# A change to a kernel

A Trainium2 kernel in raw Bass. Each change is traced through the code before it is run; then its result is given, and at the end why.

## The inputs

From the reference program:

~~~python
D_MODEL = 1024
BATCH = 1
SEQ = 128
DEPTH = 2
DEC_BATCH = 1
DEC_SEQ = 512
PAST_LEN = 128
GRID_W = 64
HY_W = D_MODEL // 2
HY_BANDS = 16
HY_FEAT = 1 + 2 * HY_BANDS
HY_HIDDEN = 64
SHORT_CONV = 3
SSM_W = D_MODEL // 2
SSM_HEAD_DIM = 64
SSM_HEADS = SSM_W // SSM_HEAD_DIM
SSM_GROUPS = 2
SSM_STATE = 64
SSM_CHUNK = 128
XBC_W = SSM_W + 2 * SSM_GROUPS * SSM_STATE
N_HEADS = 8
KV_HEADS = 2
HEAD_DIM = 64
Q_PER_KV = N_HEADS // KV_HEADS
ATT_W = N_HEADS * HEAD_DIM
KV_W = KV_HEADS * HEAD_DIM
WINDOW = 128
ATT_BLOCK = 128
BAND = ATT_BLOCK + 2 * WINDOW
ROPE_BASE = 10000.0
N_BRANCH = 3
FFN_HIDDEN = ((8 * D_MODEL + 3 * 256 - 1) // (3 * 256)) * 256
SPLIT_SIZES = (3 * HY_W, SSM_W, XBC_W, 2 * SSM_HEADS, ATT_W, KV_W, KV_W, N_BRANCH * D_MODEL)
SPLIT_IDX = tuple(int(s) for s in np.cumsum(SPLIT_SIZES)[:-1])
N_IN = sum(SPLIT_SIZES)
EPS = 1e-6
kernel_name = 'hybrid_dit_prefix_hyena_ssd_swa_step'
F32 = jnp.float32
~~~

The reference program's inputs, by name, type and shape:

~~~text
x_prompt: float32 [1, 128, 1024]
x_sample: float32 [1, 512, 1024]
c: float32 [1, 1024]
cache_k: float32 [1, 2, 128, 2, 64]
cache_v: float32 [1, 2, 128, 2, 64]
state_ssm: float32 [1, 2, 2, 8, 64, 64]
c_ctx: float32 [1024]
ada_w: float32 [2, 1024, 6144]
ada_b: float32 [2, 6144]
norm_mix_pre: float32 [2, 1024]
norm_mix_post: float32 [2, 1024]
norm_ffn_pre: float32 [2, 1024]
norm_ffn_post: float32 [2, 1024]
w_in: float32 [2, 1024, 6672]
hy_conv_w: float32 [2, 3, 1536]
hy_conv_b: float32 [2, 1536]
hy_w1: float32 [2, 33, 64]
hy_b1: float32 [2, 64]
hy_freq1: float32 [2, 64]
hy_w2: float32 [2, 64, 64]
hy_b2: float32 [2, 64]
hy_freq2: float32 [2, 64]
hy_w3: float32 [2, 64, 2048]
hy_decay: float32 [2, 2048]
hy_bias: float32 [2, 2, 512]
ssm_conv_w: float32 [2, 3, 768]
ssm_conv_b: float32 [2, 768]
ssm_a_log: float32 [2, 2, 8]
ssm_dt_bias: float32 [2, 2, 8]
ssm_d: float32 [2, 2, 8]
ssm_norm: float32 [2, 512]
attn_sink: float32 [2, 8]
hy_proj: float32 [2, 512, 1024]
ssm_proj: float32 [2, 512, 1024]
attn_proj: float32 [2, 512, 1024]
w_out: float32 [2, 1024, 1024]
ffn_w_gate: float32 [2, 1024, 2816]
ffn_w_up: float32 [2, 1024, 2816]
ffn_w_down: float32 [2, 2816, 1024]
~~~

## The kernel

This version passes the check below. Parts that the changes do not touch are left out, as marked.

~~~python
from contextlib import ExitStack
import numpy as np
import concourse.bass as bass
from concourse import mybir
ALU = mybir.AluOpType
ACT = mybir.ActivationFunctionType
F32 = mybir.dt.float32
F32R = mybir.dt.float32r
P = 128
D = 1024
DEPTH = 2
LP, LS = 128, 512
T = LP + LS
NT = T // P
# ... lines 15 to 20 left out
HEADS, HD = 8, 64
# ... lines 22 to 27 left out
IN_HY, IN_Z, IN_XBC, IN_DT, IN_Q, IN_K, IN_V, IN_G = 0, 1536, 2048, 2816, 2832, 3344, 3472, 3600
N_IN = 6672
QT = 2
# ... lines 31 to 36 left out
RING_SIZE = (RAW + 2 * PARTS) * WB
ADA_WB = 2 * WB
FPARTS = ((0, 6), (6, 6), (12, 6), (18, 4))
LAST = len(FPARTS) - 1
# ... lines 41 to 47 stand in the diff
               ("cos_odd_t", LS), ("sin_even_t", LS), ("sin_odd_t", LS)):
    CONST[_n] = (_at, _w)
    _at += _w
N_CONST = CONST["cos_even"][0]
N_FIRST = CONST["t_le_i"][0]
N_DFT = _at - N_CONST
LH = LS // 2
def latents_by_parity(a):
    return np.concatenate([a[..., 0::2], a[..., 1::2]], -1)
def constant_tables():
    c = np.zeros((P, N_CONST + N_DFT), np.float64)
    def put(name, a):
        at, w = CONST[name]
        c[:a.shape[0], at:at + w] = a.reshape(a.shape[0], -1)
    p, f = np.arange(P)[:, None], np.arange(P)[None]
    put("ident", (p == f) * 1.0)
    put("ones", np.ones((P, P)))
    put("t_le_i", (p <= f) * 1.0)
# ... lines 66 to 71 stand in the diff
            rot[m + 16, m] = -1.0
        else:
            rot[m - 16, m] = 1.0
    put("rotate", rot)
    nq = HD // 4
    inv = 10000.0 ** (-np.arange(nq) / nq)
    tok = np.arange(LS)
    pos = np.stack([tok // GRID_W, tok % GRID_W])
    ang = np.zeros((P, LS))
    for m in range(P):
        ang[m] = pos[(m % HD) // 32] * np.float32(inv[m % 16])
    put("cos", np.cos(ang))
    put("sin", np.sin(ang))
    before = np.where(f >= p, 0.0, NEG)
    after = np.where(f <= p, 0.0, NEG)
# ... lines 87 to 121 left out
for _n, _w in (("mix_pre", 8), ("mix_post", 8), ("ffn_pre", 8), ("ffn_post", 8), ("hy_w", 36), ("hy_b", 12),
               ("ssm_w", 18), ("ssm_b", 6), ("ssm_norm", 4)):
# ... lines 124 to 129 left out
        self.known, self.named, self.count, self.layer = known, {}, 0, 0
# ... lines 131 to 143 left out
def build(nc, A, O, known):
    tiles = ExitStack()
    with tiles:
        def sb(name, cols, rows=P):
# ... lines 148 to 151 left out
        def K(name, a=0, b=None, rows=P):
            at, w = CONST[name]
            if at >= N_CONST:
                return arena[0:rows, DFT_AT + at - N_CONST + a:DFT_AT + at - N_CONST + (w if b is None else b)]
            return const[0:rows, at + a:at + (w if b is None else b)]
# ... lines 157 to 174 left out
        dt_bias = sb("dt_bias", 16)
        neg_a = sb("neg_a", 16)
        dskip2 = sb("dskip2", 16)
        dskip = sb("dskip", 4)
        sinks = sb("sinks", 8)
        DFT_AT = 20760
        arena, arena_parts = sb_and_parts("arena", DFT_AT + (KD + 1) * T)
        ps = tiles.enter_context(nc.psum_tensor("ps", [P, 4 * 1024], F32))
        tensor_done, vector_done = sem("tensor_done"), sem("vector_done")
# ... lines 184 to 191 left out
        Tn, Vc, Sc, Gp = (Steps(known.get(e, {})) for e in "TVSG")
        def slot(s):
            return ps[:, 1024 * s:1024 * s + 1024]
        def tokens(s):
            return ps[:, 1024 * s + 512 - T // 2:1024 * s + 512 + T // 2]
# ... lines 197 to 207 left out
def programs(nc, A, O, env):
    K, tiled, xT, hT, ring, pcols, bcols, modTs = (
        env[n] for n in ("K", "tiled", "xT", "hT", "ring", "pcols", "bcols", "modTs"))
    scale_pres, gain_posts, condT, dt_bias, neg_a = (
        env[n] for n in ("scale_pres", "gain_posts", "condT", "dt_bias", "neg_a"))
    dskip2, dskip, sinks, arena, slot, tokens = (env[n] for n in ("dskip2", "dskip", "sinks", "arena", "slot", "tokens"))
    tensor_done, vector_done, scalar_done, pool_done = (env[n] for n in ("tensor_done", "vector_done", "scalar_done", "pool_done"))
# ... lines 215 to 223 left out
    Tn, Vc, Sc, Gp = (env[n] for n in ("Tn", "Vc", "Sc", "Gp"))
# ... lines 225 to 235 left out
    xbc = tiled(arena, 2560, 6)
    BT, CT = xbc[:, 4, :], xbc[:, 5, :]
    x_tok = arena[:, 6400:6400 + NT * 512].rearrange("p (c n) -> p c n", c=NT)
    B_tok = arena[:, 8960:8960 + T].rearrange("p (c n) -> p c n", c=NT)
    at = 8960 + T
    dts = arena[:, at:at + 80].rearrange("p (c m) -> p c m", c=NT)
    dA = arena[:, at + 80:at + 160].rearrange("p (c m) -> p c m", c=NT)
    w_end = arena[:, at + 160:at + 240].rearrange("p (r c h) -> p r c h", r=2, c=NT)
# ... lines 244 to 249 left out
    xdt = [[arena[:, at:at + 512], arena[:, at + 512:at + 1024]],
           [H_end.rearrange("p r n -> p (r n)"), ring[:, SSD_AT + 2560:SSD_AT + 3072]]]
    xw_at = at + 1024
    xw = [arena[:, at + 1024:at + 1536], arena[:, at + 1536:at + 2048]]
# ... lines 254 to 260 stand in the diff
    C_dec = [arena[:, a:a + 1024].rearrange("p (r n) -> p r n", r=2) for a in (at, xw_at)]
    E_acc = C_dec
    end_rows = arena[0:64, at:at + 1024]
    G_tri = [a.rearrange("p (r g n) -> p r g n", r=2, g=2)
             for a in (arena[:, at + 1024:at + 1536], ring[:, SSD_AT + 2048:SSD_AT + 2560])]
    at += 1536
    xskip = xbc[:, 0:4, :]
# ... lines 268 to 277 left out
    FILT_AT = RAW * WB
    hid2 = ring[:, FILT_AT:FILT_AT + T]
    w3 = [ring[:, FILT_AT + T + 1024 * i:FILT_AT + T + 1024 * i + 512] for i in range(2)]
    decay = [ring[:, FILT_AT + T + 1024 * i:FILT_AT + T + 1024 * (i + 1)].rearrange("p (r n) -> p r n", r=2) for i in (2, 3)]
    arg_2 = arena[:, 15360:15360 + T]
# ... lines 283 to 335 left out
    def layer_blocks(l):
        def w_in_block(name, kind, lo, cols=QT * P):
            block_of((l,) + name, kind, KD, cols, k_major(A["w_in"][l], lo, cols))
        def ada_block(owner, j):
            ada_order.append((owner, j))
# ... lines 341 to 349 stand in the diff
            w_in_block(("hy", j), "whole", IN_HY + QT * P * j)
        for j in range(2):
            block_of((l, "q", j), "q", KD, QT * P, j)
        w_in_block(("kv",), "parts", IN_K)
        for j in IN_ATTENTION:
            ada_block(l, j)
        for b in range(3):
            for oq in range(4):
                w_in_block(("gate", oq, b), "parts", IN_G + D * b + QT * P * oq)
# ... lines 359 to 400 left out
    def raw_view(n):
        _, _, k, cols, _ = blocks[n]
# ... lines 403 to 409 left out
    def part_view(m, low):
        _, _, k, cols, _ = blocks[split_blocks[m]]
# ... lines 412 to 418 left out
    def weights(pe, *key):
        landed(pe, index[key])
        return raw_view(index[key])
# ... lines 422 to 425 left out
    def weight_parts(pe, *name):
        return weight_parts_of(pe, (Tn.layer,) + name)
    def split_hi(sc, m):
# ... lines 429 to 435 left out
        Sc(sc.copy(part_view(m, 0), raw_view(n)).then_inc(scalar_done, 1), "hi", m)
# ... lines 437 to 445 left out
    def take(pe, *name, reuse=None):
        key = Tn.key(*name[1:])
        s = order[0] if reuse is None else [u and u[1] for u in uses].index(reuse)
        if uses[s]:
            engine, old = uses[s]
            if engine == "V":
                pe.wait_ge(vector_done, Vc.at(old))
            else:
                pe.wait_ge(scalar_done, Sc.at(old))
        uses[s] = name[0], key
        order.remove(s)
        order.append(s)
        Tn.named[("slot",) + key] = s
        return s
    def w_used_of(key):
        Tn.mark("used", index[key])
    def w_used(*name):
        w_used_of((Tn.layer,) + name)
    def used(*name):
        return Tn.known.get(("slot",) + Tn.key(*name), 0)
    HALVES = ((0, T // 2), (T // 2, T))
# ... lines 467 to 472 left out
    def dense_half(pe, dst, w, at, rhs, half, after=None):
        (w_hi, w_lo), (x_hi, x_lo) = w, rhs
        lo, hi = HALVES[half]
# ... lines 476 to 485 left out
        lo, hi = HALVES[half]
# ... lines 487 to 495 left out
    def dense_parts(pe, s, w, o, rhs, cols=P, after=None):
        (w_hi, w_lo), (x_hi, x_lo) = w, rhs
        n = len(x_hi)
        for k in range(n):
            if after:
                after(k)
            oc = slice(o * cols, (o + 1) * cols)
            for i, (a, x) in enumerate(((w_hi, x_hi), (w_hi, x_lo), (w_lo, x_hi))):
                for lo, hi in HALVES:
                    m = pe.matmul(tokens(s)[0:cols, lo:hi], a[:, k, oc], x[k][:, lo:hi],
                                  start=k == 0 and i == 0, stop=k == n - 1 and i == 2)
        return m
    def tile_list(t, n=KD):
        return [t[:, k, :] for k in range(n)]
    hk = tile_list(hT)
    h1 = (tile_list(h_hi), tile_list(h_lo[0]))
# ... lines 512 to 515 left out
        for lo, hi in HALVES:
# ... lines 517 to 521 left out
        Sc(sc.activation(lnvar, tokens(s), ACT.Ln, scale=1.0 / width, bias=K("eps")).then_inc(scalar_done, 1), "ln", name)
        sc.wait_ge(scalar_done, Sc["ln", name])
        Sc(sc.activation(rstd, lnvar, ACT.Exp, scale=-0.5).then_inc(scalar_done, 1), "rstd", name)
# ... lines 525 to 538 left out
        lo, hi = HALVES[half]
# ... lines 540 to 563 left out
        lo, hi = HALVES[half]
# ... lines 565 to 571 left out
        lo, hi = HALVES[half]
# ... lines 573 to 579 left out
        for lo, hi, c in SPANS[half]:
# ... lines 581 to 583 left out
        lo, hi = HALVES[half]
# ... lines 585 to 587 left out
        lo, hi = HALVES[half]
# ... lines 589 to 593 left out
        for lo, hi, c in SPANS[half]:
# ... lines 595 to 598 left out
        lo, hi = HALVES[half]
# ... lines 600 to 605 left out
        lo, hi = HALVES[half]
# ... lines 607 to 707 left out
    with nc.Block() as block:
        @block.tensor
        def _(pe):
# ... lines 711 to 729 left out
            def rows_turned(pe, owner):
# ... lines 731 to 735 left out
                Tn(pe.transpose(slot(s)[:, 560:564], hrow, K("ident", 0, 4, 4)).then_inc(tensor_done, 1), "pcol", owner)
# ... lines 737 to 753 left out
                    m = pe.transpose(token_tiles(s)[:, n * P:(n + 1) * P], xrows[:, n, k * P:(k + 1) * P], K("ident"))
# ... lines 755 to 757 left out
            Tn(pe.transpose(slot(s)[:, 0:16], crow, K("ident", 0, 16, 16)).then_inc(tensor_done, 1), "cond")
# ... lines 759 to 770 left out
            for l in range(DEPTH):
                at_layer(l)
                def hidden(n, lhs, rhs):
                    s = take(pe, "V", "arg", n)
                    for lo, hi in HALVES:
                        m = pe.matmul(tokens(s)[0:HID * n, lo:hi], lhs, rhs[:, lo:hi], start=True, stop=True)
                    Tn(m.then_inc(tensor_done, 1), "arg", n)
                opening_tensor(pe, 2 * l - 1)
                if l == 0:
# ... lines 780 to 786 stand in the diff
                    Tn(dense_parts(pe, s, w, o % QT, h1).then_inc(tensor_done, 1), "conv", "xbc", o)
                    if o % QT == QT - 1:
                        w_used("xbc", o // QT)
# ... lines 790 to 815 stand in the diff
                    pe.matmul(slot(s)[:, 40 * r:40 * r + 40].rearrange("p (c h) -> p c h", c=NT), K(tri),
                              dA[:, :, 8 * r:8 * r + 8], start=True, stop=True)
                dAg = dA.rearrange("p c (r g h) -> p c r g h", r=2, g=2)
                for g in range(2):
                    for r in range(2):
# ... lines 821 to 826 stand in the diff
                    for half in range(2):
                        m = pe.matmul(slot(s)[:, 512 * half:512 * half + 512], K(("t_gt_j", "t_lt_j")[r]),
                                      dA_tri[:, r, 512 * half:512 * half + 512], start=True, stop=True)
                    Tn(m.then_inc(tensor_done, 1), "seg", c, r)
                    if c >= 1:
                        s = take(pe, "S", "acc", c, r)
                        for g in range(2):
                            m = pe.matmul(slot(s)[64 * g:64 * g + 64, 0:512], K("ones", 0, 64),
                                          dA_tri[:, r, 512 * g:512 * g + 512], start=True, stop=True)
                        Tn(m.then_inc(tensor_done, 1), "acc", c, r)
                def scores_of(c):
# ... lines 838 to 841 left out
                    Tn(m.then_inc(tensor_done, 1), "G", c)
# ... lines 843 to 845 left out
                for i, (c, r) in enumerate(CHAIN):
# ... lines 847 to 850 left out
                    pe.wait_ge(vector_done, Vc["xw", c, r])
# ... lines 852 to 863 left out
                def outputs(c):
                    pe.wait_ge(vector_done, Vc["S", c, 1])
# ... lines 866 to 887 left out
                def filter_tile(i, c):
                    pe.wait_ge(w3_in, 64 * (l + 1))
                    pe.wait_ge(scalar_done, Sc["hid", 2])
# ... lines 891 to 896 left out
                def q_projection(o):
# ... lines 898 to 900 left out
                    Tn(dense(pe, s, w, o % QT, hk).then_inc(tensor_done, 1), "q", o)
# ... lines 902 to 937 left out
                    Tn(dense(pe, s, w, o % QT, hk).then_inc(tensor_done, 1), "conv", "hy", o)
                    if o % QT == QT - 1:
                        w_used("hy", o // QT)
                def turn(b, o):
                    pe.wait_ge(vector_done, Vc["conv4", "hy", 4 * b + o])
                    s = take(pe, "S", "turn", b, o)
                    raw = conv_raw[o % 2]
# ... lines 945 to 947 left out
                        m = pe.transpose(token_tiles(s)[:, c * P:(c + 1) * P], src, K("ident"))
# ... lines 949 to 1025 left out
                    m = pe.transpose(token_tiles(s)[:, c * P:(c + 1) * P], vT[:, c * P:(c + 1) * P], K("ident"))
# ... lines 1027 to 1030 left out
                Tn(pe.transpose(slot(s)[:, 512:640], kT[:, 0:P], K("ident")).then_inc(tensor_done, 1), "kcT")
# ... lines 1032 to 1101 left out
                for i, (f0, nf) in enumerate(FPARTS):
                    for j in range(max(1, f0 // QT), (f0 + nf) // QT):
                        for u, name in enumerate(("fgate", "fup")):
                            w = weight_parts(pe, "up", u, j)
                            for o in range(QT):
                                s = take(pe, "SV"[u], name, QT * j + o)
                                Tn(dense_parts(pe, s, w, o, h2).then_inc(tensor_done, 1), name, QT * j + o)
# ... lines 1109 to 1135 left out
        def _(dve):
# ... lines 1137 to 1141 left out
            def modulation(owner, lo, n, *name):
# ... lines 1143 to 1145 left out
                got = slot(used("mcol", *name))[:, 0:2 * n].rearrange("p (n c) -> p n c", c=2)
                Vc(dve.tensor_tensor(modTs[owner][:, lo:lo + n, :], got, b, ALU.add).then_inc(vector_done, 1), "mcol", *name)
# ... lines 1148 to 1178 left out
            for l in range(DEPTH):
# ... lines 1180 to 1185 left out
                for e in range(2):
                    half = slice(64 * e, 64 * e + 64)
                    Vc(dve.tensor_tensor(dskip[half, :], dskip2[half, e:8:2], dskip2[half, 8 + e:16:2], ALU.add)
                       .then_inc(vector_done, 1), "dskip")
                dve.wait_ge(scalar_done, Sc["exp_a"])
                Vc(dve.tensor_scalar(neg_a[:, :], neg_a[:, :], -1.0, None, ALU.mult).then_inc(vector_done, 1), "neg_a")
                def row(name, k, rows=1):
                    return pcol[:, ROWS[name][0] + k:ROWS[name][0] + k + rows]
                def arg(n):
                    dve.wait_ge(tensor_done, Tn["arg", n])
# ... lines 1196 to 1202 stand in the diff
                    pi = float(np.nextafter(np.float32(np.pi), np.float32(0)))
                    dve.wait_ge(vector_done, Vc.count)
                    Vc(dve.tensor_scalar(turns, h, float(np.float32(1 / TWO_PI)), big, ALU.mult, ALU.add).then_inc(vector_done, 1))
                    dve.wait_ge(vector_done, Vc.count)
                    Vc(dve.tensor_scalar(turns, turns, -big, None, ALU.add).then_inc(vector_done, 1))
                    for part_ in (hi, lo):
                        dve.wait_ge(vector_done, Vc.count)
                        Vc(dve.scalar_tensor_tensor(out=h, in0=turns, scalar=-part_, in1=h, op0=ALU.mult, op1=ALU.add)
                           .then_inc(vector_done, 1))
                    dve.wait_ge(vector_done, Vc.count)
                    Vc(dve.tensor_scalar(h, h, pi, -pi, ALU.min, ALU.max).then_inc(vector_done, 1), "arg_in", n)
                arg(1)
                split_lo(dve, split_index("xbc", 1))
                def conv(kind, o, dst, name):
                    dve.wait_ge(tensor_done, Tn["conv", kind, o])
                    src = tokens(used("conv", kind, o))
                    n = {"xbc": 6, "hy": 12}[kind]
                    tag = {"xbc": "ssm", "hy": "hy"}[kind]
                    w = [row(tag + "_w", n * j + o) for j in range(3)]
                    Vc(dve.tensor_scalar(dst, src, w[1], row(tag + "_b", o), ALU.mult, ALU.add).then_inc(vector_done, 1))
                    for lo, hi in ((0, LP), (LP, T)):
                        dve.wait_ge(vector_done, Vc.count)
                        Vc(dve.scalar_tensor_tensor(out=dst[:, lo + 1:hi], in0=src[:, lo:hi - 1], scalar=w[0],
                                                    in1=dst[:, lo + 1:hi], op0=ALU.mult, op1=ALU.add).then_inc(vector_done, 1))
                        dve.wait_ge(vector_done, Vc.count)
# ... lines 1228 to 1269 stand in the diff
                Vc(dve.tensor_copy(H[:, 1, 3, :], h0[:, 1, :]).then_inc(vector_done, 1), "H0")
                for c in range(NT):
                    dve.wait_ge(tensor_done, Tn["x_tok", c])
# ... lines 1273 to 1281 stand in the diff
                    return dts[:, c, 8 * r:8 * r + 8].unsqueeze(2).broadcast_to([P, HEADS, HD])
                def masked_scores(c):
# ... lines 1284 to 1292 stand in the diff
                        Vc(dve.tensor_tensor(heads(xdt[c % 2][r]), heads(x_tok[:, c, :]), dt_of(c, r), ALU.mult)
                           .then_inc(vector_done, 1))
                def decayed_scores(c):
                    for r in range(2):
                        dve.wait_ge(scalar_done, Sc["acc" if c else "seg", c, r])
                        if c:
                            cb = CT[:, c * P:(c + 1) * P].unsqueeze(1).broadcast_to([P, 4, P])
# ... lines 1300 to 1317 stand in the diff
                    if i and i % 2 == 0:
                        later_modulation(l, IN_CHAIN[i // 2 - 1])
                    if i + 1 < len(CHAIN):
                        weighted(i + 1)
                    dve.wait_ge(tensor_done, Tn["state", c, r])
                    got = slot(used("state", c, r))[:, 0:256]
                    if c == 0:
                        Vc(dve.tensor_copy(H_end[:, r, :], got).then_inc(vector_done, 1), "state", c, r)
                        continue
                    to = c + 1 if r == 0 else c - 1
                    dec = chunk_decay[:, c, r, :].unsqueeze(2).broadcast_to([P, 4, 64])
# ... lines 1329 to 1331 left out
                    dve.wait_ge(vector_done, Vc.count)
                    Vc(dve.tensor_tensor(H[:, r, to - 1, :], H[:, r, to - 1, :], got, ALU.add)
                       .then_inc(vector_done, 1), "state", c, r)
                later_modulation(l, IN_CHAIN[-1])
                dve.wait_ge(tensor_done, Tn["end_rows"])
# ... lines 1337 to 1342 stand in the diff
                       .then_inc(vector_done, 1), "y", c)
                decayed_scores(0)
                for c in range(1, NT):
# ... lines 1346 to 1349 left out
                dve.wait_ge(vector_done, Vc.count)
                for o in range(4):
                    Vc(dve.tensor_tensor(zg[:, o, :], zg[:, o, :], xskip[:, o, :], ALU.mult).then_inc(vector_done, 1), "yz", o)
# ... lines 1353 to 1356 left out
                def filter_tile(i, c):
# ... lines 1358 to 1363 left out
                    dve.wait_ge(vector_done, Vc.count)
                    if c <= 1:
                        if c == 0:
                            dve.wait_ge(filt_in, 16 * (6 * l + 5 + i))
                        Vc(dve.tensor_tensor(fsum[0:1, c, :], fsum[0:1, c, :], bias_row, ALU.add).then_inc(vector_done, 1))
                        Vc(dve.memset(hb[0:1, :], 0.0).then_inc(vector_done, 1), "bias", i, c)
                        dve.wait_ge(vector_done, Vc.count)
                    Vc(dve.tensor_tensor(fdif[:, c, :], fsum[:, c, :], hb, ALU.subtract).then_inc(vector_done, 1))
                    dve.wait_ge(vector_done, Vc.count)
                    Vc(dve.tensor_tensor(fsum[:, c, :], fsum[:, c, :], hb, ALU.add).then_inc(vector_done, 1), "fsum", i, c)
                def spectrum(i):
                    def op(out, a, b, how, *name):
                        Vc(dve.tensor_tensor(out, a, b, how).then_inc(vector_done, 1), *name)
                    def complex_product(yr, ys, ur, us, kr, ks, *name):
# ... lines 1378 to 1381 left out
                        dve.wait_ge(vector_done, Vc.count)
                        op(yr, yr, prod_a, ALU.subtract)
                        op(ys, ys, prod_b, ALU.add, *name)
                        dve.wait_ge(vector_done, Vc.count)
# ... lines 1386 to 1393 left out
                    for a in range(2):
# ... lines 1395 to 1401 left out
                        dve.wait_ge(vector_done, Vc.count)
# ... lines 1403 to 1405 left out
                        dve.wait_ge(vector_done, Vc.count)
# ... lines 1407 to 1430 left out
                def rope(o):
# ... lines 1432 to 1438 left out
                    dve.wait_ge(vector_done, Vc.count)
                    Vc(dve.tensor_tensor(x, x, rot_tmp[o % 2], ALU.add).then_inc(vector_done, 1), "rope", o)
# ... lines 1441 to 1443 left out
                dve.wait_ge(vector_done, Vc.count)
                for o in range(4):
# ... lines 1446 to 1448 left out
                    got = token_tiles(used("hyY", o))
# ... lines 1450 to 1632 left out
        def _(sc):
# ... lines 1634 to 1658 left out
            for l in range(DEPTH):
# ... lines 1660 to 1664 left out
                Sc(sc.activation(neg_a[:, :], neg_a[:, :], ACT.Exp).then_inc(scalar_done, 1), "exp_a")
                for half, (lo, hi) in enumerate(HALVES):
                    sc.wait_ge(tensor_done, Tn["seam", 2 * l - 1, "group", half])
                    for o in range(4):
                        which = ("first", "second")[o // 2]
                        src = pair_tile(used("seam", 2 * l - 1, which, half), o % 2)
                        Sc(sc.activation(zg[:, o, lo:hi], src, ACT.Silu).then_inc(scalar_done, 1), "seam", 2 * l - 1, which, half)
# ... lines 1672 to 1697 stand in the diff
                            ada_rows(sc, l, j)
                    for r in range(2):
                        sc.wait_ge(tensor_done, Tn["seg", c, r])
                        if c >= 2:
                            sc.wait_ge(tensor_done, Tn["y", c - 2])
                        Sc(sc.activation(E_seg[c % 2][:, r, :], slot(used("seg", c, r)), ACT.Exp).then_inc(scalar_done, 1), "seg", c, r)
# ... lines 1704 to 1715 left out
                def decays(i, c):
# ... lines 1717 to 1720 left out
                    Sc(sc.activation(fsum[:, c, :], decay[i][:, 0, :], ACT.Exp, scale=K("neg_t", c, c + 1)).then_inc(scalar_done, 1))
                    Sc(sc.activation(hb_tmp[c % 2], decay[i][:, 1, :], ACT.Exp, scale=K("neg_t", c, c + 1))
                       .then_inc(scalar_done, 1), "decay", i, c)
                def filter_spectrum(i):
                    def weigh(dst, src, w, *name):
                        Sc(sc.activation(dst, src, ACT.Identity, scale=w).then_inc(scalar_done, 1), *name)
                    sc.wait_ge(tensor_done, Tn["K", i, "p"])
# ... lines 1728 to 1738 left out
                            sc.wait_ge(tensor_done, Tn["K", i, a, kind])
# ... lines 1740 to 1747 left out
                def q_kept(o):
                    sc.wait_ge(tensor_done, Tn["q", o])
                    Sc(sc.copy(qT[o] if o < 4 else kT, tokens(used("q", o))).then_inc(scalar_done, 1), "q", o)
                def odd_sums(i):
                    for a in range(2):
                        for kind, dst in zip(("cos", "sin"), U_odd[a]):
# ... lines 1754 to 1756 left out
                            if a == 0 and kind == "sin":
                                Sc(sc.copy(U_mid, slot(used("U", i, a, kind))[0:1, 0:512]).then_inc(scalar_done, 1))
                            Sc(sc.copy(dst, slot(used("U", i, a, kind))[:, 512:1024]).then_inc(scalar_done, 1), "U_odd", i, a)
                sc.wait_ge(vector_done, Vc["ssmY", 3])
                for b in range(2):
                    for o in range(4):
# ... lines 1763 to 1768 left out
                        Sc(sc.copy(dst, token_tiles(used("turn", b, o)).rearrange("p (c n) -> p c n", c=NT)).then_inc(scalar_done, 1), "turn", b, o)
# ... lines 1770 to 1781 left out
                for k in range(KD):
                    Sc(sc.copy(h_hi[:, k, :], hT[:, k, :]).then_inc(scalar_done, 1), "h_hi", "att", k)
                q_kept(4)
                sc.wait_ge(tensor_done, Tn["vT"])
                Sc(sc.copy(vT, tokens(used("vT"))).then_inc(scalar_done, 1), "vT")
                sc.wait_ge(tensor_done, Tn["v"])
                Sc(sc.copy(v_att.rearrange("p c n -> p (c n)"), token_tiles(used("v"))).then_inc(scalar_done, 1), "v")
                sc.wait_ge(tensor_done, Tn["kcT"])
                s = used("kcT")
                Sc(sc.copy(k_rows, slot(s)[:, 512:640]).then_inc(scalar_done, 1), "k_rows")
                Sc(sc.copy(kcT, slot(s)[:, 0:P]).then_inc(scalar_done, 1), "kcT")
                def exps(n):
# ... lines 1794 to 1799 left out
                    Sc(sc.activation(stat[:, n, 4:6], stat[:, n, 4:6], ACT.Exp).then_inc(scalar_done, 1), "exp", n)
# ... lines 1801 to 1822 left out
                def branch_high(b):
# ... lines 1824 to 1829 left out
                    for k in range(4):
                        Sc(sc.copy(y_hi[b][k], (hyY, ssmY, attY)[b][:, k, :]).then_inc(scalar_done, 1), "y_hi", b, k)
# ... lines 1832 to 1850 left out
                def mixed(o, lo, hi, src, *which):
                    Sc(sc.copy(mix[:, o, lo:hi], src).then_inc(scalar_done, 1))
# ... lines 1853 to 1881 left out
                for i, (f0, nf) in enumerate(FPARTS):
                    for j in range(f0 // QT, (f0 + nf) // QT):
# ... lines 1884 to 1892 left out
                        for f in range(QT * j, QT * (j + 1)):
                            sc.wait_ge(vector_done, Vc["fup", f])
                            Sc(sc.copy(a_hi[i][:, f - f0, :], act[f % 2]).then_inc(scalar_done, 1), "a_hi", f)
# ... lines 1896 to 1899 left out
                    for o in range(KD):
                        if o % QT == 0:
                            split_hi(sc, split_index("down", i, o // QT) + 1)
                        if i == 0:
                            sc.wait_ge(tensor_done, Tn["down", i, o])
                            Sc(sc.copy(mix2[:, o, :], tokens(used("down", i, o))).then_inc(scalar_done, 1), "down", i, o)
# ... lines 1906 to 1929 left out
            for n in range(3):
                sc.wait_ge(tensor_done, Tn["out row", n])
                Sc(sc.copy(yrows[:, n, :], slot(used("out row", n))).then_inc(scalar_done, 1), "out row", n)
        @block.gpsimd
        def _(pool):
            for l in range(DEPTH):
                at_layer(l)
# ... lines 1937 to 1942 stand in the diff
                            pool.wait_ge(tensor_done, Tn["acc", c - 1, r] if c > 1 else Tn["seg", 0, r])
                        tri = K(("t_le_i", "t_ge_i")[r]).unsqueeze(1).broadcast_to([P, HEADS, P])
                        d = dA[:, c, 8 * r:8 * r + 8].unsqueeze(2).broadcast_to([P, HEADS, P])
                        Gp(pool.tensor_tensor(dA_tri[:, r, :].rearrange("p (h n) -> p h n", h=HEADS), tri, d, ALU.mult)
                           .then_inc(pool_done, 1), "dA_tri", c, r)
                add_squares(pool, "ssm", 4)
                def mirrored(even, odd, mirror, sign):
                    a, b = (even, odd) if sign > 0 else (odd, even)
                    Gp(pool.tensor_tensor(mirror, a, b, ALU.subtract).then_inc(pool_done, 1))
                    pool.wait_ge(pool_done, Gp.count)
                    Gp(pool.tensor_tensor(even, even, odd, ALU.add).then_inc(pool_done, 1))
                for i in range(2):
# ... lines 1955 to 1961 left out
                    for a in range(2):
                        pool.wait_ge(vector_done, Vc["Y", i, a])
                        mirrored(Yr[:, 1 + a, :], T_c, Yr[:, 3 + a, :], 1)
                        Gp(pool.tensor_tensor(Ys[:, 3 + a, :], Ys[:, 1 + a, :], T_s, ALU.add).then_inc(pool_done, 1))
                        pool.wait_ge(pool_done, Gp.count)
                        Gp(pool.tensor_tensor(Ys[:, 1 + a, :], Ys[:, 1 + a, :], T_s, ALU.subtract).then_inc(pool_done, 1), "Y", i, a)
                        if a == 0:
# ... lines 1969 to 1973 left out
                            pool.wait_ge(pool_done, Gp.count)
                            op(Ys[0:1, 1, :], mid_a, mid_b, ALU.subtract)
                            pool.wait_ge(pool_done, Gp.count)
                            op(mid_a, mid[0], K_mid[1], ALU.mult)
                            op(mid_b, mid[1], K_mid[0], ALU.mult)
                            pool.wait_ge(pool_done, Gp.count)
                            op(Ys[0:1, 3, :], mid_a, mid_b, ALU.add)
                i = 0
                for b in (1, 2):
                    for oq in range(4):
                        for o in range(QT):
# ... lines 1985 to 1988 left out
                            Gp(pool.tensor_tensor(merged[:, m, :], merged[:, m, :], part[i % 2], ALU.add).then_inc(pool_done, 1), "added", i)
                            Gp.mark("merged", m, b)
                            i += 1
                def add_square(q, k, lo, hi):
                    if k > 1:
                        pool.wait_ge(pool_done, Gp.count)
                    Gp(pool.tensor_tensor(hT[:, 0, lo:hi], hT[:, 0, lo:hi], hT[:, k, lo:hi], ALU.add).then_inc(pool_done, 1),
# ... lines 1996 to 2006 left out
        def _(sp):
            def row_loads(sp, l):
# ... lines 2009 to 2016 left out
                for j, src in enumerate(("hy_b1", "hy_freq1", "hy_b2", "hy_freq2")):
                    for twice in range(2):
                        sp.dma_start(hrow[j:j + 1, HID * twice:HID * twice + HID], A[src][l].unsqueeze(0)).then_inc(hidden_in, 16)
                sp.dma_start(dt_bias[:, :], A["ssm_dt_bias"][l].rearrange("r h -> (r h)").partition_broadcast(P)).then_inc(rowvec_in, 16)
                sp.dma_start(neg_a[:, :], A["ssm_a_log"][l].rearrange("r h -> (r h)").partition_broadcast(P)).then_inc(rowvec_in, 16)
# ... lines 2022 to 2064 left out
                        sp.wait_ge(tensor_done, Tn["H0"])
# ... lines 2066 to 2097 left out
                        sp.wait_ge(tensor_done, Tn["used", n - RAW])
# ... lines 2099 to 2146 left out
~~~

## The check

Each version is built for the chip and then run in the instruction-level simulator with its race detector on. The run must end, and the outputs must be finite and agree with the reference within bounds. A version can fail by a data race, a semaphore race, a deadlock, NaN or inf, wrong values, a read of memory that it has not written, or a refusal by the build. The simulator fills memory that was never written with NaN and refuses most reads of bytes that still belong to an earlier tile.

## Change 1, to the kernel above

~~~diff
--- before.py
+++ after.py
@@ -41,7 +41,7 @@
 TWO_PI = 2.0 * np.pi
 CONST = {}
 _at = 0
-for _n, _w in (("ident", P), ("ones", P), ("eps", 1), ("pick", 2), ("t_le_i", P), ("t_ge_i", P), ("t_gt_j", P), ("t_lt_j", P), ("rotate", P),
+for _n, _w in (("ident", P), ("ones", P), ("eps", 1), ("pick", 2), ("t_le_i", P), ("t_ge_i", P), ("t_gt_j", P), ("t_lt_j", P), ("rotate", P), ("gather", 16),
                ("cos", LS), ("sin", LS), ("mask", 512), ("mask_first", 384), ("dft_c_p", P), ("dft_s_p", P),
                ("idft_s_p", P), ("spec_w", 3), ("neg_t", NT),
                ("cos_even", LS), ("cos_odd", LS), ("sin_even", LS), ("sin_odd", LS),
@@ -66,6 +66,7 @@
     put("t_ge_i", (p >= f) * 1.0)
     put("t_gt_j", (p > f) * 1.0)
     put("t_lt_j", (p < f) * 1.0)
+    put("gather", (p % 32 == np.arange(16)[None]) * 1.0)
     rot = np.zeros((P, P))
     for m in range(P):
         if m % 32 < 16:
@@ -254,7 +255,7 @@
     at += 2048
     dA_tri = arena[:, at:at + 2048].rearrange("p (r n) -> p r n", r=2)
     E_seg = [a.rearrange("p (r n) -> p r n", r=2) for a in (arena[:, at + 2048:at + 4096], ring[:, SSD_AT:SSD_AT + 2048])]
-    dt_row = arena[0:16, at:at + T]
+    dt_row = arena[:, 16000:16000 + T]
     init_rows = arena[0:64, 19720:20744]
     sp_a, sp_b, sp_c = (arena[:, at + 3072 + 80 * i:at + 3152 + 80 * i] for i in range(3))
     at += 4096
@@ -341,9 +342,9 @@
             block_of((owner, "ada", j), "whole", KD, QT * P, k_major(A["ada_w"][owner], QT * P * j, QT * P))
         for j in range(2):
             w_in_block(("z", j), "parts", IN_Z + QT * P * j)
+        w_in_block(("dt",), "whole", IN_DT, 32)
         for j in range(3):
             w_in_block(("xbc", j), "parts", IN_XBC + QT * P * j)
-        w_in_block(("dt",), "parts", IN_DT, 16)
         for j in IN_CHAIN:
             ada_block(l, j)
         for j in range(6):
@@ -780,7 +781,22 @@
                     pe.wait_ge(const_in, 16)
                 pe.wait_ge(filt_in, 16 * (6 * l + 4))
                 hidden(1, w1sb, feat)
+                w = weights(pe, l, "dt")
+                s = take(pe, "S", "dt_row")
+                for lo, hi in HALVES:
+                    for k in range(2):
+                        for q in range(4):
+                            m = pe.matmul(tokens(s)[32 * q:32 * q + 32, lo:hi], w[:, 2 * q + k, :], hk[2 * q + k][:, lo:hi],
+                                          start=k == 0, stop=k == 1)
+                Tn(m.then_inc(tensor_done, 1), "dt_row")
+                w_used("dt")
                 for o in range(6):
+                    if o == 1:
+                        s = take(pe, "V", "dt_tok")
+                        pe.wait_ge(scalar_done, Sc["dt_row"])
+                        for c in range(NT):
+                            m = pe.matmul(slot(s)[:, 16 * c:16 * c + 16], dt_row[:, c * P:(c + 1) * P], K("gather"), start=True, stop=True)
+                        Tn(m.then_inc(tensor_done, 1), "dt_tok")
                     if o % QT == 0:
                         w = weight_parts(pe, "xbc", o // QT)
                     s = take(pe, "V", "conv", "xbc", o)
@@ -790,26 +806,11 @@
                     if o == 2:
                         pe.wait_ge(scalar_done, Sc["hid", 1])
                         hidden(2, w2_twice, hid1)
-                w = weight_parts(pe, "dt")
-                s = take(pe, "S", "dt_row")
-                Tn(dense_parts(pe, s, w, 0, h1, cols=16).then_inc(tensor_done, 1), "dt_row")
-                w_used("dt")
-                s = take(pe, "V", "dt_tok")
-                pe.wait_ge(scalar_done, Sc["dt_row"])
-                for c in range(NT):
-                    m = pe.transpose(slot(s)[:, 16 * c:16 * c + 16], dt_row[:, c * P:(c + 1) * P], K("ident", 0, 16, 16))
-                Tn(m.then_inc(tensor_done, 1), "dt_tok")
                 pe.wait_ge(state_in, 64 * (l + 1))
                 s = take(pe, "V", "H0")
                 for i in range(8):
                     m = pe.transpose(slot(s)[:, 64 * i:64 * i + 64], init_rows[:, 128 * i:128 * (i + 1)], K("ident", 0, 64, 64))
                 Tn(m.then_inc(tensor_done, 1), "H0")
-                pe.wait_ge(scalar_done, Sc["xbc", 5])
-                for c in range(NT):
-                    s = take(pe, "V", "x_tok", c)
-                    for o in range(5):
-                        m = pe.transpose(slot(s)[:, 128 * o:128 * (o + 1)], xbc[:, o, c * P:(c + 1) * P], K("ident"))
-                    Tn(m.then_inc(tensor_done, 1), "x_tok", c)
                 pe.wait_ge(vector_done, Vc["dA"])
                 s = take(pe, "S", "decays")
                 for r, tri in enumerate(("t_gt_j", "t_lt_j")):
@@ -821,6 +822,12 @@
                         m = pe.matmul(slot(s)[64 * g:64 * g + 64, 512 + 20 * r:532 + 20 * r].rearrange("p (c h) -> p c h", c=NT),
                                       K("ones", 0, 64), dAg[:, :, r, g, :], start=True, stop=True)
                 Tn(m.then_inc(tensor_done, 1), "decays")
+                pe.wait_ge(scalar_done, Sc["xbc", 5])
+                for c in range(NT):
+                    s = take(pe, "V", "x_tok", c)
+                    for o in range(5):
+                        m = pe.transpose(slot(s)[:, 128 * o:128 * (o + 1)], xbc[:, o, c * P:(c + 1) * P], K("ident"))
+                    Tn(m.then_inc(tensor_done, 1), "x_tok", c)
                 def decay_sums(c, r):
                     pe.wait_ge(pool_done, Gp["dA_tri", c, r])
                     s = take(pe, "S", "seg", c, r)
@@ -1196,7 +1203,7 @@
                     h, turns, n_rows = (hid1, arg_2)[n - 1], arg_k[0:HID * n, :], HID * n
                     b, fr = (bcol[0:n_rows, 48 + 2 * (n - 1) + i:49 + 2 * (n - 1) + i] for i in range(2))
                     Vc(dve.tensor_scalar(h, tokens(used("arg", n))[0:n_rows, :], b, fr, ALU.add, ALU.mult)
-                       .then_inc(vector_done, 1))
+                       .then_inc(vector_done, 1), "arg", n)
                     big = 1.5 * 2.0 ** 23
                     hi = float(np.float32(6.28125))
                     lo = float(np.float32(TWO_PI - hi))
@@ -1228,42 +1235,44 @@
                         Vc(dve.scalar_tensor_tensor(out=dst[:, lo:hi - 1], in0=src[:, lo + 1:hi], scalar=w[2],
                                                     in1=dst[:, lo:hi - 1], op0=ALU.mult, op1=ALU.add).then_inc(vector_done, 1))
                     Vc.mark("conv", kind, o); Vc.mark(*name)
+                def step_sizes():
+                    dve.wait_ge(tensor_done, Tn["dt_tok"])
+                    raw = slot(used("dt_tok"))[:, 0:80].rearrange("p (c m) -> p c m", c=NT)
+                    v, e, u = sp_a, sp_b, sp_c
+                    v3 = v.rearrange("p (c m) -> p c m", c=NT)
+                    Vc(dve.tensor_tensor(v3, raw, dt_bias[:, :].unsqueeze(1).broadcast_to([P, NT, 16]), ALU.add)
+                       .then_inc(vector_done, 1), "dt_tok")
+                    dve.wait_ge(vector_done, Vc.count)
+                    Vc(dve.scalar_tensor_tensor(out=e, in0=v, scalar=-1.0, in1=v, op0=ALU.mult, op1=ALU.min)
+                       .then_inc(vector_done, 1), "dt_abs")
+                    dve.wait_ge(scalar_done, Sc["dt_exp"])
+                    Vc(dve.tensor_scalar(u, e, 1.0, None, ALU.add).then_inc(vector_done, 1), "dt_u")
+                    dve.wait_ge(vector_done, Vc.count)
+                    flat = dts.rearrange("p c m -> p (c m)")
+                    dAf = dA.rearrange("p c m -> p (c m)")
+                    Vc(dve.scalar_tensor_tensor(out=e, in0=u, scalar=-1.0, in1=e, op0=ALU.add, op1=ALU.subtract)
+                       .then_inc(vector_done, 1))
+                    Vc(dve.reciprocal(dAf, u).then_inc(vector_done, 1), "u_inverse")
+                    dve.wait_ge(vector_done, Vc.count)
+                    Vc(dve.tensor_tensor(e, e, dAf, ALU.mult).then_inc(vector_done, 1))
+                    dve.wait_ge(vector_done, Vc.count)
+                    Vc(dve.scalar_tensor_tensor(out=flat, in0=v, scalar=0.0, in1=e, op0=ALU.max, op1=ALU.subtract)
+                       .then_inc(vector_done, 1))
+                    dve.wait_ge(vector_done, Vc.count)
+                    dve.wait_ge(scalar_done, Sc["dt_ln"])
+                    Vc(dve.tensor_tensor(flat, flat, u, ALU.add).then_inc(vector_done, 1))
+                    dve.wait_ge(vector_done, Vc.count)
+                    Vc(dve.tensor_tensor(dA, dts, neg_a[:, :].unsqueeze(1).broadcast_to([P, NT, 16]), ALU.mult)
+                       .then_inc(vector_done, 1), "dA")
                 for o in range(6):
                     if o % QT == 0:
-                        if o:
+                        if o == QT:
                             split_lo(dve, split_index("xbc", o // QT) + 1)
                     conv("xbc", o, xbc[:, o, :], ("conv4", "xbc", o))
+                    if o == 0:
+                        step_sizes()
                     if o == 2:
                         arg(2)
-                dve.wait_ge(tensor_done, Tn["dt_tok"])
-                raw = slot(used("dt_tok"))[:, 0:80].rearrange("p (c m) -> p c m", c=NT)
-                v, e, u = sp_a, sp_b, sp_c
-                v3 = v.rearrange("p (c m) -> p c m", c=NT)
-                Vc(dve.tensor_tensor(v3, raw, dt_bias[:, :].unsqueeze(1).broadcast_to([P, NT, 16]), ALU.add)
-                   .then_inc(vector_done, 1), "dt_tok")
-                dve.wait_ge(vector_done, Vc.count)
-                Vc(dve.scalar_tensor_tensor(out=e, in0=v, scalar=-1.0, in1=v, op0=ALU.mult, op1=ALU.min)
-                   .then_inc(vector_done, 1), "dt_abs")
-                dve.wait_ge(scalar_done, Sc["dt_exp"])
-                Vc(dve.tensor_scalar(u, e, 1.0, None, ALU.add).then_inc(vector_done, 1), "dt_u")
-                dve.wait_ge(vector_done, Vc.count)
-                dve.wait_ge(tensor_done, Tn["H0"])
-                flat = dts.rearrange("p c m -> p (c m)")
-                dAf = dA.rearrange("p c m -> p (c m)")
-                Vc(dve.scalar_tensor_tensor(out=e, in0=u, scalar=-1.0, in1=e, op0=ALU.add, op1=ALU.subtract)
-                   .then_inc(vector_done, 1))
-                Vc(dve.reciprocal(dAf, u).then_inc(vector_done, 1), "u_inverse")
-                dve.wait_ge(vector_done, Vc.count)
-                Vc(dve.tensor_tensor(e, e, dAf, ALU.mult).then_inc(vector_done, 1))
-                dve.wait_ge(vector_done, Vc.count)
-                Vc(dve.scalar_tensor_tensor(out=flat, in0=v, scalar=0.0, in1=e, op0=ALU.max, op1=ALU.subtract)
-                   .then_inc(vector_done, 1))
-                dve.wait_ge(vector_done, Vc.count)
-                dve.wait_ge(scalar_done, Sc["dt_ln"])
-                Vc(dve.tensor_tensor(flat, flat, u, ALU.add).then_inc(vector_done, 1))
-                dve.wait_ge(vector_done, Vc.count)
-                Vc(dve.tensor_tensor(dA, dts, neg_a[:, :].unsqueeze(1).broadcast_to([P, NT, 16]), ALU.mult)
-                   .then_inc(vector_done, 1), "dA")
                 dve.wait_ge(tensor_done, Tn["H0"])
                 h0 = slot(used("H0"))[:, 0:512].rearrange("p (r n) -> p r n", r=2)
                 Vc(dve.tensor_copy(H[:, 0, 0, :], h0[:, 0, :]).then_inc(vector_done, 1))
@@ -1273,9 +1282,6 @@
                     s = used("x_tok", c)
                     Vc(dve.tensor_copy(x_tok[:, c, :], slot(s)[:, 0:512]).then_inc(vector_done, 1))
                     Vc(dve.tensor_copy(B_tok[:, c, :], slot(s)[:, 512:640]).then_inc(vector_done, 1), "x_tok", c)
-                for o in range(4):
-                    Vc(dve.tensor_scalar(xskip[:, o, :], xskip[:, o, :], dskip[:, o:o + 1], None, ALU.mult)
-                       .then_inc(vector_done, 1), "xskip", o)
                 def heads(x):
                     return x.rearrange("p (h n) -> p h n", h=HEADS)
                 def dt_of(c, r):
@@ -1284,9 +1290,9 @@
                     dve.wait_ge(tensor_done, Tn["G", c])
                     s = used("G", c)
                     for r, tri in enumerate(("t_le_i", "t_ge_i")):
-                        for g in range(2):
-                            Vc(dve.tensor_tensor(G_tri[c % 2][:, r, g, :], slot(s)[:, 512 * g:512 * g + 128], K(tri), ALU.mult)
-                               .then_inc(vector_done, 1), "G", c)
+                        got = slot(s).rearrange("p (g n) -> p g n", g=2)[:, :, 0:P]
+                        Vc(dve.tensor_tensor(G_tri[c % 2][:, r], got, K(tri).unsqueeze(1).broadcast_to([P, 2, P]), ALU.mult)
+                           .then_inc(vector_done, 1), "G", c)
                     for r in range(2):
                         if c >= 2:
                             dve.wait_ge(tensor_done, Tn["y", c - 2])
@@ -1300,18 +1306,17 @@
                             d = C_dec[c % 2][:, r, :].rearrange("p (h n) -> p h n", h=4)
                             Vc(dve.tensor_tensor(d, d, cb, ALU.mult).then_inc(vector_done, 1))
                         dve.wait_ge(vector_done, Vc["G", c])
-                        for g in range(2):
-                            ev = E_seg[c % 2][:, r, 512 * g:512 * g + 512].rearrange("p (h n) -> p h n", h=4)
-                            Vc(dve.tensor_tensor(ev, ev, G_tri[c % 2][:, r, g, :].unsqueeze(1).broadcast_to([P, 4, P]), ALU.mult)
-                               .then_inc(vector_done, 1), "S", c, r)
+                        ev = E_seg[c % 2][:, r, :].rearrange("p (g h n) -> p g h n", g=2, h=4)
+                        Vc(dve.tensor_tensor(ev, ev, G_tri[c % 2][:, r].unsqueeze(2).broadcast_to([P, 2, 4, P]), ALU.mult)
+                           .then_inc(vector_done, 1), "S", c, r)
                 dve.wait_ge(scalar_done, Sc["decays"])
+                Vc(dve.tensor_tensor(w_end, w_end, dts.rearrange("p c (r h) -> p r c h", r=2), ALU.mult).then_inc(vector_done, 1))
+                dve.wait_ge(vector_done, Vc.count)
                 def weighted(i):
                     c, r = CHAIN[i]
                     xwi = heads(xw[i % 2])
-                    Vc(dve.tensor_tensor(xwi, heads(x_tok[:, c, :]), dt_of(c, r), ALU.mult).then_inc(vector_done, 1))
-                    dve.wait_ge(vector_done, Vc.count)
-                    Vc(dve.tensor_tensor(xwi, xwi, w_end[:, r, c, :].unsqueeze(2).broadcast_to([P, HEADS, HD]), ALU.mult)
-                       .then_inc(vector_done, 1), "xw", c, r)
+                    weight = w_end[:, r, c, :].unsqueeze(2).broadcast_to([P, HEADS, HD])
+                    Vc(dve.tensor_tensor(xwi, heads(x_tok[:, c, :]), weight, ALU.mult).then_inc(vector_done, 1), "xw", c, r)
                 weighted(0)
                 masked_scores(0)
                 for i, (c, r) in enumerate(CHAIN):
@@ -1337,6 +1342,8 @@
                 Vc(dve.tensor_copy(end_rows, slot(used("end_rows"))[0:64, 0:1024]).then_inc(vector_done, 1), "end_rows")
                 def outputs(c):
                     dve.wait_ge(tensor_done, Tn["y", c])
+                    if c == 0:
+                        dve.wait_ge(scalar_done, Sc["xskip"])
                     yv = xskip.rearrange("p (g o) n -> p g o n", g=2)[:, :, :, c * P:(c + 1) * P]
                     got = slot(used("y", c)).rearrange("p (g o n) -> p g o n", g=2, o=4)[:, :, 0:2, :]
                     Vc(dve.tensor_tensor(yv, yv, got, ALU.add)
@@ -1672,26 +1679,34 @@
                 sc.wait_ge(vector_done, Vc["arg_in", 1])
                 Sc(sc.activation(hid1, hid1, ACT.Sin).then_inc(scalar_done, 1), "hid", 1)
                 split_hi(sc, split_index("xbc", 1))
+                sc.wait_ge(tensor_done, Tn["dt_row"])
+                Sc(sc.copy(dt_row, tokens(used("dt_row"))).then_inc(scalar_done, 1), "dt_row")
                 for o in range(6):
-                    if o and o % QT == 0:
+                    if o == QT:
                         split_hi(sc, split_index("xbc", o // QT) + 1)
                     sc.wait_ge(vector_done, Vc["conv4", "xbc", o])
                     Sc(sc.activation(xbc[:, o, :], xbc[:, o, :], ACT.Silu).then_inc(scalar_done, 1), "xbc", o)
-                sc.wait_ge(tensor_done, Tn["dt_row"])
-                Sc(sc.copy(dt_row, tokens(used("dt_row"))[0:16, :]).then_inc(scalar_done, 1), "dt_row")
-                sc.wait_ge(vector_done, Vc["arg_in", 2])
-                Sc(sc.activation(hid2, arg_2, ACT.Sin).then_inc(scalar_done, 1), "hid", 2)
+                    if o == 0:
+                        sc.preload_act_table_set("natural_log_exp_and_others")
+                        sc.wait_ge(vector_done, Vc["dt_abs"])
+                        Sc(sc.activation(sp_b, sp_b, ACT.Exp).then_inc(scalar_done, 1), "dt_exp")
+                        sc.wait_ge(vector_done, Vc["u_inverse"])
+                        Sc(sc.activation(sp_c, sp_c, ACT.Ln).then_inc(scalar_done, 1), "dt_ln")
+                    if o == 3:
+                        sc.wait_ge(vector_done, Vc["arg_in", 2])
+                        Sc(sc.activation(hid2, arg_2, ACT.Sin).then_inc(scalar_done, 1), "hid", 2)
                 sc.preload_act_table_set("natural_log_exp_and_others")
-                sc.wait_ge(vector_done, Vc["dt_abs"])
-                Sc(sc.activation(sp_b, sp_b, ACT.Exp).then_inc(scalar_done, 1), "dt_exp")
-                sc.wait_ge(vector_done, Vc["u_inverse"])
-                Sc(sc.activation(sp_c, sp_c, ACT.Ln).then_inc(scalar_done, 1), "dt_ln")
                 sc.wait_ge(tensor_done, Tn["decays"])
                 s = used("decays")
                 Sc(sc.activation(w_end.rearrange("p r c h -> p (r c h)"), slot(s)[:, 0:80], ACT.Exp).then_inc(scalar_done, 1))
                 Sc(sc.activation(chunk_decay.rearrange("p c r h -> p r c h"),
                                  slot(s)[:, 512:552].rearrange("p (r c h) -> p r c h", r=2, c=NT), ACT.Exp)
                    .then_inc(scalar_done, 1), "decays")
+                sc.wait_ge(tensor_done, Tn["x_tok", NT - 1])
+                sc.wait_ge(vector_done, Vc["dskip"])
+                for o in range(4):
+                    Sc(sc.activation(xskip[:, o, :], xskip[:, o, :], ACT.Identity, scale=dskip[:, o:o + 1])
+                       .then_inc(scalar_done, 1), "xskip")
                 for c in range(NT):
                     if c == 1:
                         for j in IN_CHAIN:
@@ -1937,6 +1952,8 @@
                 if l == 0:
                     pool.wait_ge(const_in, 16)
                 pool.wait_ge(vector_done, Vc["dA"])
+                pool.wait_ge(tensor_done, Tn["conv", "xbc", 5])
+                pool.wait_ge(scalar_done, Sc["hid", 2])
                 for c in range(NT):
                     for r in range(2):
                         if c >= 1:
~~~

### Trace

1. Hunks in order.
 - `CONST` gains `("gather", 16)` after `rotate`, below `N_CONST`; `put("gather", ...)` fills it.
 - `dt_row` moves from `arena[0:16, at:at + T]` to `arena[:, 16000:16000 + T]`, on all 128 partitions.
 - The `dt` block becomes "whole", 32 columns, loaded before `xbc`.
 - Tensor queue: `dt_row` goes before the xbc loop as four column tiles, `dt_tok` to `o == 1`, `decays` ahead of `x_tok`.
 - `arg` gets a name. `step_sizes` runs after conv 0. `split_lo` runs only at `o == QT`, and the `H0` wait inside the step sizes goes.
 - `xskip` moves to ScalarE. `G`, `S` and `xw` use wider operations, and `w_end` is multiplied by `dts`.
 - ScalarE: the `dt_row` copy is early, Exp/Ln come at `o == 0`, and `hid2` at `o == 3`.
 - Pool gains waits on `conv xbc 5` and `hid 2`.

2. Does the four-tile sum keep its accumulation bits? `tokens(s)` covers columns 192 to 832 of a slot. `HALVES` gives 192:512 and 512:832, one bank each. In each half, k=0 starts quadrants 0 to 3 and k=1 adds in each. The Trainium skill, PSUM page, says a starting matmul clears only its bank × the quadrants it writes, so q=1 starting does not clear q=0. Contraction tiles 2q+k run 0,1 / 2,3 / 4,5 / 6,7, so all eight are covered once.

3. Does `gather` rebuild the value? For chunk c the stationary operand is `dt_row[:, c*P:(c+1)*P]`, 128×128, and the moving one is 128×16, with a one where p % 32 equals j. Output column j sums partitions j, 32+j, 64+j and 96+j. Block columns 16 to 31 belong to `IN_Q` (2816+16 = 2832) and meet zero rows. `dt_tok` columns end at 80, inside one bank. For the constants, layer 0 executes `pe.wait_ge(const_in, 16)` first. The arithmetic is right.

4. PSUM slot releases. With four slots the takes run arg 1, dt_row, conv 0, dt_tok, conv 1, conv 2, arg 2, conv 3, conv 4, conv 5, H0. Conv 1 reuses arg 1's slot, now released by `"arg", n`. Conv 2 reuses dt_row's, released by `Sc["dt_row"]`, and conv 3 dt_tok's, released by `Vc["dt_tok"]`. H0 reuses arg 2's. Each release names the operation that reads the slot.

5. Is there a cycle? Tensor at `o == 1` needs the ScalarE copy. That copy follows `hid 1` and `split_hi` of xbc 1, neither needing conv 1 on the printed lines. DVE conv 0 needs only conv 0. `step_sizes` needs `dt_tok`, then `dt_exp`, which ScalarE issues after Silu 0. `dt_ln` waits `u_inverse`, which DVE issues before needing `dt_ln`. `hid 2` at `o == 3` needs `arg_in 2`, issued after conv 2 and before conv 3. No cycle appears.

6. Does the new `dt_row` range meet another tenant? It spans 16000:16640; `arg_2` ends at exactly 16000. Where `arg_k`, `hid1` and `h_lo` lie is in left-out lines. The later tenants `dA_tri` and `E_seg` come after: Pool waits `dA`, which follows `dt_tok`, the last reader of `dt_row`. Pool also waits `Sc["hid", 2]`, the last reader of `arg_2`.

7. `xskip` on ScalarE overwrites xbc tiles 0 to 3. Their transposes are finished by `sc.wait_ge(tensor_done, Tn["x_tok", NT - 1])`, since matmuls complete in order. Its scale waits on `Vc["dskip"]`, and DVE's first use waits on `Sc["xskip"]` at c == 0.

8. The wide DVE operations. `got` is [P,2,128] with step 512 in PSUM, the only PSUM input. `ev` and its broadcast are [P,2,4,128], three free dims, with in1 in SBUF. `w_end * dts` matches the order r, c, h, and a `Vc.count` wait precedes `weighted(0)`. Then `xw` = x · dt · decay as before. These close.

9. Does dropping the `H0` wait expose `dts` or `dA`? Between the old `dt_tok` and `H0` the tensor queue read only `init_rows` (19720:20744). But `dts` is now written while convs 1 to 5 still read `h1`. `dts` sits at 9600:9680; the place of `h_lo` is not printed. Open, not shown to fail.

10. Now `hid2`. `FILT_AT = RAW * WB` and `hid2 = ring[:, FILT_AT:FILT_AT + T]`. With `RING_SIZE = (RAW + 2 * PARTS) * WB`, the RAW blocks come first by these sizes, so `hid2` begins where the 2·PARTS split-weight buffers begin. Which of those tensors is alive when ScalarE writes it?

11. Before the change, ScalarE wrote `hid2` after Silu of all six tiles and after `Tn["dt_row"]`. Every dense product using split weights of xbc or dt had then completed, so no part buffer was being read.

12. After it, ScalarE at `o == 2` runs `split_hi` for xbc 2. At `o == 3` it waits `Vc["conv4", "xbc", 3]`, does Silu 3, waits `arg_in 2`, and writes 640 columns of `hid2`. What it has observed on the tensor side is conv 3. Conv 4 and conv 5 then take `w_hi` and `w_lo` of xbc 2, split on ScalarE two iterations earlier. No wait on `Tn["conv", "xbc", 5]` stands before the Sin; that wait was added only to Pool.

13. Does xbc 2 use the first part buffer? `part_view` and the value of PARTS are left out, so this is not proved. The split order in layer 0 is z0, z1, xbc0, xbc1, xbc2, numbers 0 to 4. The code prepares one block ahead (`split_index("xbc", 1)` before the loop, then the `+ 1`), the pattern of two alternating buffers. With two dealt in turn to every split block from number 0 on, number 4 would be in buffer 0, whose high part would begin at `FILT_AT`. With three dealt in the same way, number 3 would be there and conv 3 would already have closed it. The printed pattern points to two.

14. Weighing. Dt arithmetic, PSUM groups, slot releases, queue order and `xskip` all close. The riskiest access is the Sin into `hid2` at `o == 3`, with conv 4 and 5 still to read split weights and nothing ordering the two. If buffer 0 holds xbc 2, the write races with those reads and is met in layer 0 before any output is compared. Second is `dts` or `sp_*` beside an unprinted neighbour, of the same class. The forecast is a data race, with real doubt because the buffer mapping is not printed.

Verdict before the run: it fails with a data race (chance of passing: 40 in 100).

### Result

The version failed with a data race.

~~~text
RaceCondition: Single-core race (core 0)
WRITE(weights) without proper synchronization with prior op READ(weights_parts_50) which is PE instruction #7725, but this WRITE is only synchronized with PE instructions through #7721.
Prior Instruction I-8652 :  PE Matmult out=[dt.float32@ps_set+512:[[4096, 128], [1, 320]]] in=[dt.float32r@arena_parts_51_set+10560:[[26520, 128], [1, 320]], dt.float32r@weights_parts_50_set+4096:[[12288, 128], [1, 128]]] start_tensor_calc=False stop_tensor_calc=False tile_size=(128, 128) tile_position=(0, 0) 
Current Instruction I-21022 : ACT Activation wait:S[vector_done]>=1004 out=[dt.float32@weights_set+4096:[[12288, 128], [1, 640]]] in=[dt.float32@arena_set+15360:[[26520, 128], [1, 640]], 0, 1, 0] func=ActivationFunctionType.Sin  update:S[scalar_done]++1
~~~

## Trying a fix

Step 12 found it. The Sin is I-21022, writing `hid2` at weights column 4096. PE #7725, reading `weights_parts` column 4096, matches conv 4's fourth matmul, while the Sin is ordered only through #7721, conv 3's last. It belongs after Silu 5.

~~~diff
--- before.py
+++ after.py
@@ -1693,7 +1693,6 @@
                         sc.wait_ge(vector_done, Vc["u_inverse"])
                         Sc(sc.activation(sp_c, sp_c, ACT.Ln).then_inc(scalar_done, 1), "dt_ln")
-                    if o == 3:
-                        sc.wait_ge(vector_done, Vc["arg_in", 2])
-                        Sc(sc.activation(hid2, arg_2, ACT.Sin).then_inc(scalar_done, 1), "hid", 2)
+                sc.wait_ge(vector_done, Vc["arg_in", 2])
+                Sc(sc.activation(hid2, arg_2, ACT.Sin).then_inc(scalar_done, 1), "hid", 2)
                 sc.preload_act_table_set("natural_log_exp_and_others")
                 sc.wait_ge(tensor_done, Tn["decays"])
~~~

Silu 5 waits for `Vc["conv4", "xbc", 5]`, which DVE signals only after `Tn["conv", "xbc", 5]`, so conv 4 and conv 5 have finished reading the parts before the Sin. No printed wait needs `hid 2` earlier; Pool's wait comes before `dA_tri` and is still met. What remains is a second race hidden by the first: later unprinted uses of the arena, or layer 1, where one split block fewer per layer may change which part buffer is used. Chance of passing: 80 in 100.

The patched version passed the check.

The pass confirms that the Sin after the loop closes the reported race and shows no second one in the simulator; the patched version was not run on a chip. It cures the fault: the reads of conv 4 and conv 5 are over. It gives up the change's `if o == 3` place and that overlap. Tying #7721 to "conv 3's last" is likely rather than proved: the message names no product.

## Why change 1 failed

A write into bytes that another name shares must be ordered after their last reader, not the latest product consumed. Before the change, the full loop and the `Tn["dt_row"]` wait gave that order.

The rule comes from the code and the message; the Trainium skill's overview likewise calls unsynchronised concurrent access to one memory a real hazard. A chip could multiply by sines instead of weights; not run.

The trace in hindsight. Steps 10 to 12 decided it. Step 12 is false in one detail: `w_lo` of xbc 2 is not split on ScalarE, since `split_lo(dve, ...)` stands on VectorE's queue. Step 1 is false in saying that `xw` uses a wider operation: one product replaces two at the same width. Step 13 rested on left-out lines and guessed two buffers; the read at 4096 confirms that the first buffer was still in use.

Step 9 is false in "the tensor queue read only `init_rows`": the H0 transposes also read `K("ident", 0, 64, 64)`. Its open doubt shrinks: x_lo starts at 10560 − 320 = 10240, likely `h_lo`, above `dts` at 9600:9680.

Step 14's "met in layer 0" is unsupported; a wait at 1004 likely means layer 1, while step 13 counted its split numbers for layer 0. Its second suspicion, `dts` or `sp_*`, stands unchanged in the patched version, which passed the simulator.

To carry over. When a change moves a write into a buffer that shares bytes with weight buffers to an earlier place on its queue, check that the waits already passed there cover the last matmul reading those weights, not just the latest product consumed.
